# A change to a kernel

A Trainium2 kernel in raw Bass. Each change is traced through the code before it is run; then its result is given, and at the end why.

## The inputs

From the reference program:

~~~python
D_MODEL = 1024
BATCH = 1
SEQ = 512
DEPTH = 1
GDN_HEADS = 4
GDN_HEAD_DIM = 128
GDN_WIDTH = GDN_HEADS * GDN_HEAD_DIM
GDN_CONV = 4
GDN_CHUNK = 64
DIL_HEADS = 8
DIL_HEAD_DIM = 64
DIL_WIDTH = DIL_HEADS * DIL_HEAD_DIM
DIL_PATTERNS = ((128, 1), (512, 4), (2048, 16))
BAND_BLOCK = 128
MIX_WIDTH = GDN_WIDTH + DIL_WIDTH
IN_COLS = 3 * GDN_WIDTH + GDN_WIDTH + 2 * GDN_HEADS + 3 * DIL_WIDTH
D_FF = 2816
FFN_CONV = 3
EPS = 1e-6
DEPTH_2 = 2
GRID_W = 64
CTX_LEN = 256
EXPAND = 2
D_INNER = EXPAND * D_MODEL
HG_HEAD_DIM = 128
HG_HEADS = D_INNER // HG_HEAD_DIM
HG_STREAMS = 5
FT_GROUPS = 8
FT_GROUP_DIM = D_INNER // FT_GROUPS
CHUNK = 64
N_MIXERS = 2
N_HGRN = (DEPTH_2 + 1) // 2
N_FOURIER = DEPTH_2 // 2
_drawn_inputs = setup_inputs
def setup_inputs(seed=0):
    out = dict(first_inputs(seed))
    for name, value in second_inputs(seed + 1).items():
        if name != "x":
            out[name + "_2"] = value
    return out
def setup_inputs(seed=0):
    import zlib
    import numpy as np
    out = dict(_drawn_inputs(seed))
    spreads = {}
    factors = {'norm1_w': 3.5,
     'gdn_norm_w': 6.387,
     'norm2_w': 4.152,
     'final_norm_w': 2.822,
     'ctx_2': 8.0,
     'c_ctx_2': 8.0,
     'ada_b_2': 5.586,
     'norm_g_2': 3.419,
     'hg_lb_logits_2': 6.839,
     'hg_norm_g_2': 6.336}
    for name, (base, spread) in spreads.items():
        noise = np.random.default_rng([zlib.crc32(name.encode()), seed]).standard_normal(out[name].shape)
        drawn = base * np.exp(spread * noise) if base else spread * noise
        out[name] = __import__('jax').numpy.asarray(drawn.astype(out[name].dtype))
    for name, factor in factors.items():
        out[name] = (out[name] * factor).astype(out[name].dtype)
    return out
~~~

## The kernel

This version passes the check below. Parts that the changes do not touch are left out, as marked.

~~~python
from contextlib import ExitStack
import numpy as np
import concourse.bass as bass
from concourse import mybir
F32 = mybir.dt.float32
F32R = mybir.dt.float32r
U32 = mybir.dt.uint32
ALU = mybir.AluOpType
ACT = mybir.ActivationFunctionType
AX = mybir.AxisListType
P = 128
T = 512
# ... lines 13 to 23 left out
CT = 256
# ... lines 25 to 38 left out
NROWS = _at
NV = 3 * P
assert NROWS <= NV
BLOCKS = 12
SQ_ADDS = {1: 0, 2: 6, 3: 12, 5: 24, 6: 30}
SQ_SUMS = {1: 0, 2: 2, 3: 4, 5: 10, 6: 12}
def host_constants():
    i = np.arange(P)
    ident = np.eye(P)
    upper = (i[:, None] <= i[None, :]) * 1.0
    lev = []
    for h in [1, 2, 4, 8, 16, 32, 64]:
        same = (i[:, None] // (2 * h)) == (i[None, :] // (2 * h))
        first, second = (i // h) % 2 == 0, (i // h) % 2 == 1
        lev.append((same & first[:, None] & second[None, :]) * 1.0)
    cnt = []
    for dist in [3, 2, 1, 0]:
        d = i[:, None] - i[None, :] + dist * P
        cnt.append(((d >= 0) & (d <= 128)) * 1.0 + ((d >= 0) & (d % 4 == 0)) + ((d >= 0) & (d % 16 == 0)))
    cnt = np.concatenate(cnt, 1)
    neg = np.where(cnt > 0, 0.0, -1e30)
    cf = np.concatenate([ident, upper] + lev + [cnt, neg], 1).astype(np.float32)
    m = [np.eye(P)]
    for h in [1, 2, 4, 8, 16, 32, 64]:
        same = (i[:, None] // (2 * h)) == (i[None, :] // (2 * h))
        m.append(same & ((i[:, None] // h) % 2 != (i[None, :] // h) % 2))
    hm = np.stack(m, 1).astype(np.uint32)
    hc = np.stack([hm[i, :INNER, B * (i // B) + q] for q in range(B)], 2).astype(np.uint32)
    c = np.arange(GDIM)
    turn = 2 * np.pi * (np.outer(c, c) % GDIM) / GDIM
    dch = np.concatenate([np.cos(turn), np.sin(turn)], 1).astype(np.float32)
    t = np.arange(T)
    u = np.arange(T // 2 + 1)
    s = 1.0 / np.sqrt(T * GDIM)
    dtok = (s * np.concatenate([np.cos(2 * np.pi * (np.outer(t, u) % T) / T),
                                np.sin(2 * np.pi * (np.outer(t, u[1:-1]) % T) / T)], 1)).astype(np.float32)
    pick = np.zeros((P, 2), np.float32)
    pick[np.arange(4) * 32, 0] = pick[np.arange(4) * 32 + 1, 1] = 1.0
    return {"cf": cf, "hm": hm, "hc": hc, "dch": dch, "dtok": dtok, "pick": pick}
def make_units():
    units, tiles = [], []
    def add(w, rows, col, x, start=True, stop=True, ctx=False, back=0):
        if start:
            tiles.append([])
        tile = len(tiles) - 1 - back
        tiles[tile].append(sum(u["lin"] for u in units))
# ... lines 85 to 99 stand in the diff
        for s in range(5):
            add("hg_w_in", (0, 8), s * E_IN + hd * P, "h", ctx=s in (1, 2, 3))
    for n in range(EARLY):
        add("hg_w_out", (0, 8), n * P, "h", stop=False)
    for n in range(EARLY):
        add("hg_w_out", (8, 8), n * P, "g", start=False, back=EARLY - 1 - n)
    for n in range(EARLY, KT):
        add("hg_w_out", (0, 8), n * P, "h", stop=False)
        add("hg_w_out", (8, 8), n * P, "g", start=False)
    for half in range(2):
        for gi in range(4 * half, 4 * half + 4):
            for part in range(2):
                for c in range(2):
                    add("ft_w_in", (0, 8), part * E_IN + (2 * gi + c) * P, "f" if part == 0 else "h")
        for n in range(KT):
            add("ft_w_out", (8 * half, 8), n * P, "g")
    lin = 0
    seen = [0] * NST
    for n, u in enumerate(units):
        u["slot"], u["load"] = n % NST, n // NST
        if u["lin"]:
            u["lin_no"] = lin
            lin += 1
    return units, tiles
def view(ap, dims, off=0):
    return bass.AP(tensor=ap.tensor, offset=ap.offset + off, ap=[list(ap.ap[0])] + [list(x) for x in dims])
def build(nc, d, out, upto=99, debug=None):
    units, tiles = make_units()
    lin_units = [u for u in units if u["lin"]]
    n_lin = len(lin_units)
    ctx = ExitStack()
    with ctx:
        sems = {}
        def S(name):
            if name not in sems:
                sems[name] = ctx.enter_context(nc.semaphore("s_" + name))
            return sems[name]
        base = 16640
        assert nc.sbuf_base <= base
        def at(name, kib, shape, dt=F32):
            size = int(np.prod(shape[1:])) * 4
            assert base + kib * 1024 + size <= 229360, name
            return nc.alloc_sbuf_tensor_at(name, shape, dt, offset=int(base + kib * 1024))
# ... lines 143 to 151 left out
        V = at("V", 120, [P, NV])
# ... lines 153 to 165 left out
        raw = at("raw", A0 + 56, [P, 2, T + 8])
# ... lines 167 to 215 left out
        craw = at("craw", W0, [P, KT, CT])
        ctxtok = at("ctxtok", W0 + 8, [P, 2, D])
        dtok = at("dtok", A0, [P, TT, T])
        dch = at("dch", A0 + 8, [P, 2, 2 * GDIM])
        uT = at("uT", A0 + 12, [P, 2, T])
        zs = at("zs", A0 + 16, [P, 2, T])
        x2tok = at("x2tok", A0 + 20, [P, TT, D])
        zsg = at("zsg", A0 + 20, [P, 2, T])
        qsn = at("qsn", A0 + 24, [P, 2, T])
        yf = at("yf", A0 + 28, [P, 2, T])
        yg = at("yg", A0 + 32, [P, 2, T])
        ftmp = at("ftmp", A0 + 36, [P, 2, T])
        fh = at("fh", A0 + 42, [P, KT, T], F32R)
        fl = at("fl", A0 + 58, [P, KT, T], F32R)
        otok = at("otok", A0 + 42, [P, TT, D])
        xg = at("xg", A0 + 58, [P, KT, T])
        rscol = small[:, 240:244]
        sscol, r1col = small[:, 244:248], small[:, 192:196]
        bank = [ctx.enter_context(nc.psum_tensor(f"bank{i}", [P, 512], F32)) for i in range(8)]
        mcol = bank[7][:, 2 * P:2 * P + 96]
        def vcol(name, i=0):
            c = ROWS[name][0] + i
            return V[:, c:c + 1]
        def head_square(h):
            return (sq, hf)[h // 2][:, h % 2, :]
        halfeps = small[:, 0:1]
        eps2 = small[:, 3:4]
        pick = small[:, 1:3]
        ada = small[:, 32:128]
        lb, oml = small[:, 128:160], small[:, 160:192]
        acoef = small[:, 192:240]
        beta, ggc, gcc, egc, kec = (gs[:, 16 * i:16 * i + 16] for i in range(5))
        ab = gs[:, 80:96]
        t1, t2 = gs[:, 96:128], gs[:, 128:160]
        mx, nmx, den, rden = gs[:, 160:192], gs[:, 192:224], gs[:, 224:256], gs[:, 256:288]
        block = ctx.enter_context(nc.Block())
        def raw_view(u):
            return view(stage[:, u["slot"], 0, 0:1], [[2 * P, 4], [1, 2 * P]])
        def tile_last(t):
            return tiles[t][-1]
        def behind(t):
            return tiles[t][1:] if T_HO <= t < T_HO + EARLY else tiles[t]
        FIRST = {}
        for t_no in range(len(tiles)):
# ... lines 260 to 266 stand in the diff
        def high_no(l):
            return l + 1 - sum(w < l for w in whole_units)
        def whole(k):
            return hw[:, k, :]
        HF = {2: 0, 3: 1, 4: 2}
        ffn_tiles = []
        t_no = T_UP
        for r in ROUND:
            ffn_tiles.append((t_no, t_no + 2 * len(r)))
            t_no += 2 * len(r) + KT
        ft_tiles = [T_FT, T_FT + 16 + KT]
        def shift(l, s):
            return lambda k: ada[:, (24 * l + k) * 2 + s:(24 * l + k) * 2 + s + 1]
        def gate(l):
            return lambda k: ada[:, (24 * l + 16 + k) * 2:(24 * l + 16 + k) * 2 + 1]
        def coef(i):
            return lambda k: acoef[:, 8 * i + k:8 * i + k + 1]
        @block.sync
        def _(sp):
            for a in range(TT):
                sp.dma_start(xtok[:, a, :], d["x"][0, a * P:(a + 1) * P, :]).then_inc(S("x_in%d" % a), 16)
            sp.dma_start(ident[:], d["cf"][:, 0:P]).then_inc(S("ident_in"), 16)
            weights = {"w_in": d["w_in"][0], "w_out": d["w_out"][0], "w_up": d["w_up"][0], "w_down": d["w_down"][0],
                       "hg_w_in": d["hg_w_in_2"][0], "hg_w_out": d["hg_w_out_2"][0],
                       "ft_w_in": d["ft_w_in_2"][0], "ft_w_out": d["ft_w_out_2"][0]}
            def load(u):
                k0, nk = u["rows"]
                if u["w"] == "ada_w":
                    sp.dma_start(raw_view(u), d["ada_w_2"][u["layer"]][k0 * P:(k0 + nk) * P, u["col"]:u["col"] + 2 * P].rearrange(
                        "(k p) c -> p k c", p=P)).then_inc(S(f"stage_in{u['slot']}"), 16)
                    return
                w = weights[u["w"]]
                sp.dma_start(stage[:, u["slot"], 0:nk, :],
                             w[k0 * P:(k0 + nk) * P, u["col"]:u["col"] + P].rearrange("(k p) c -> p k c", p=P)
                             ).then_inc(S(f"stage_in{u['slot']}"), 16)
            for u in units[:NST]:
                load(u)
            sp.dma_start(cst[:, 0:P], d["cf"][:, P:2 * P]).then_inc(S("cst_in"), 16)
            sp.dma_start(gmask[:], d["hm"][:, 1:8, :]).then_inc(S("cst_in"), 16)
            sp.dma_start(dcnt[:], d["cf"][:, 9 * P:13 * P]).then_inc(S("cst_in"), 16)
            sp.dma_start(dneg[:], d["cf"][:, 13 * P:17 * P]).then_inc(S("cst_in"), 16)
            sp.dma_start(pick, d["pick"]).then_inc(S("cst_in"), 16)
            sp.dma_start(t1[0:1, 0:4], d["a_log"]).then_inc(S("cst_in"), 16)
            sp.dma_start(t1[0:1, 4:8], d["dt_bias"]).then_inc(S("cst_in"), 16)
            sp.dma_start(w8[:], d["w_in"][0, :, O_BA:O_BA + 8].rearrange("(k p) c -> p k c", p=P)).then_inc(S("cst_in"), 16)
            for u in units[NST:]:
                sp.wait_ge(S(f"stage_free{u['slot']}"), u["load"])
                if u["lin"] and u["tile"] == T_UP and u["start"]:
                    sp.wait_ge(S("pv_done"), DH_N // 2)
                    sp.dma_start(ctxtok[:], d["ctx_2"][0].rearrange("(a p) c -> p a c", p=P)).then_inc(S("late_in"), 16)
                if u["lin"] and u["tile"] == T_HG and u["start"]:
                    sp.wait_ge(S("flo"), FT)
                    sp.dma_start(hmask[:], d["hc"]).then_inc(S("late_in"), 16)
                if u["lin"] and u["tile"] == T_HO + 4 and u["start"]:
                    sp.wait_ge(S("y_lo"), HG)
                    sp.dma_start(dtok[:], d["dtok"].rearrange("(a p) c -> p a c", p=P)).then_inc(S("late_in"), 16)
                    sp.dma_start(dch[:], d["dch"].rearrange("(a p) c -> p a c", p=P)).then_inc(S("late_in"), 16)
                load(u)
            for a in (0, 2, 1, 3):
                if a < 2:
                    sp.wait_ge(S("x_final"), KT + 2 + a)
                else:
                    sp.wait_ge(S("out_ready"), KT + a - 2)
                sp.dma_start(out[0, a * P:(a + 1) * P, :], otok[:, a, :]).then_inc(S("stored"), 16)
            sp.wait_ge(S("stored"), 64)
        class Own:
            def __init__(self, eng, chain):
                self.eng, self.chain, self.n, self.past = eng, chain, {}, []
            def __call__(self, ins, name=None, value=None):
                name = name or self.chain
                self.n[name] = value or self.n.get(name, 0) + 1
                ins.then_inc(S(name), 1)
                self.past = self.past[-3:] + [(name, self.n[name])]
            def settle(self, back=0):
                name, value = self.past[-1 - back]
                self.eng.wait_ge(S(name), value)
        def evac_name(t):
            return f"evac{t % NLIN}"
        @block.tensor
        def _(pe):
            pos = [0]
            def unit(u, first_x=None, between=iter(()), ks=None, slots=(1, 5)):
                slot, nk = u["slot"], u["rows"][1]
                if not u["lin"]:
# ... lines 351 to 356 stand in the diff
                    w = raw_view(u)
                    for k in range(4):
                        mm = pe.matmul(bank[7][32 * k:32 * k + 32, 0:2 * P], silp[:, 4 * kh + k, :], w[:, k, :],
                                       start=(kh == 0), stop=(kh == 1))
                    mm.then_inc(S(f"stage_free{slot}"), 1)
                    return
                l, t = u["lin_no"], u["tile"]
                xh, xl = {"h": (hh, hl), "g": (gh, gl), "f": (fh, fl)}[u["x"]]
                pe.wait_ge(S(f"stage_free{slot}"), u["load"] + 1)
                if u["start"] and t >= NLIN:
                    pe.wait_ge(S(evac_name(t)), t // NLIN)
                s = l % NSPLIT
                ks = ks or list(range(nk))
                for k in ks:
                    if callable(first_x):
                        first_x(u, k)
                    elif first_x:
                        pe.wait_ge(S(first_x[0]), first_x[1] + k + 1)
                    a, b = u["start"] and k == ks[0], u["stop"] and k == ks[-1]
                    pe.matmul(bank[t % NLIN][:], wh[:, s, k, :], xh[:, k, :], start=a, stop=False)
                    pe.matmul(bank[t % NLIN][:], wh[:, s, k, :], xl[:, k, :], start=False, stop=False)
                    mm = pe.matmul(bank[t % NLIN][:], wl[:, s, k, :], xh[:, k, :], start=False, stop=b)
                    if k in slots:
                        next(between, None)
                if u["ctx"]:
                    next(between, None)
                    ci = 3 * ((t - T_HG) // 5) + (t - T_HG) % 5 - 1
                    half = [0, CT, 0][ci % 3]
                    if ci == 0:
                        pe.wait_ge(S("ada1"), 1)
                    if ci:
                        pe.wait_ge(S("cevac"), ci)
                    for k in range(nk):
                        a, b = k == 0, k == nk - 1
                        o = bank[7][:, half:half + CT]
                        pe.matmul(o, wh[:, s, k, :], ch[:, k, :], start=a, stop=False)
                        pe.matmul(o, wh[:, s, k, :], cl[:, k, :], start=False, stop=False)
                        mm = pe.matmul(o, wl[:, s, k, :], ch[:, k, :], start=False, stop=b)
                mm.then_inc(S("unit_done"), 1)
            def mod_columns(j):
                pe.wait_ge(S("mod_ev"), j + 1)
                for i in range(2):
                    c = 2 * P + 2 * (2 * j + i)
                    mm = pe.matmul(bank[7][:, c:c + 2], modrow[:, j % 2, i * P:(i + 1) * P], pick, start=True, stop=True)
                mm.then_inc(S("mod_mm"), 1)
            def whole_tile(t):
                u = units[pos[0]]
# ... lines 404 to 411 left out
            def units_to(tile, first_x=None, between=iter(())):
                while True:
                    u = units[pos[0]]
# ... lines 415 to 443 left out
            def first_products(k):
                u = units[0]
# ... lines 446 to 456 left out
            for a in range(3):
                n = min(P, NROWS - a * P)
                mm = pe.transpose(bank[4][:, a * P:a * P + n], rowsT[0:n, a, :], ident[0:n, 0:n])
            mm.then_inc(S("rows_T"), 1)
# ... lines 461 to 539 left out
            def modulation(step):
                if step - 1 in MOD_STEP:
                    mod_columns(MOD_STEP[step - 1])
                if step in MOD_STEP:
                    for _ in range(2):
                        unit(units[pos[0]])
# ... lines 546 to 637 left out
                if c < TT - 1:
                    for h in range(4):
                        mm = pe.matmul(bank[5][:, h * P:(h + 1) * P], G["kend"][:, h, :], G["u"][:, h, :], start=True, stop=True)
                    mm.then_inc(S("ds"), 1)
                if c < TT - 1:
                    scores(n + 1)
                modulation(n)
            attention_tail(32)
            modulation(32)
            weigh(3)
            assert units[pos[0]]["lin"]
            for h in range(4):
                pe.wait_ge(S("l2_sq"), 9 + h)
                pe.matmul(bank[3 + h][:], ones[:], head_square(h), start=True, stop=True).then_inc(S("l2_sum"), 1)
            first = units[pos[0]:pos[0] + 2]
            pe.wait_ge(S("ob_lo"), 4)
            for u in first:
                assert u["w"] == "w_out"
                w, o = u["lin_no"] % NSPLIT, bank[u["tile"] % NLIN]
                pe.wait_ge(S(f"stage_free{u['slot']}"), u["load"] + 1)
                pe.wait_ge(S(evac_name(u["tile"])), u["tile"] // NLIN)
                for k in range(4, KT):
                    pe.matmul(o[:], wh[:, w, k, :], gh[:, k, :], start=(k == 4), stop=False)
                    pe.matmul(o[:], wh[:, w, k, :], gl[:, k, :], start=False, stop=False)
                    pe.matmul(o[:], wl[:, w, k, :], gh[:, k, :], start=False, stop=False)
            for k in range(4):
                pe.wait_ge(S("oa_lo"), k + 1)
                for u in first:
                    w, o = u["lin_no"] % NSPLIT, bank[u["tile"] % NLIN]
                    pe.matmul(o[:], wh[:, w, k, :], gh[:, k, :], start=False, stop=False)
                    pe.matmul(o[:], wh[:, w, k, :], gl[:, k, :], start=False, stop=False)
                    mm = pe.matmul(o[:], wl[:, w, k, :], gh[:, k, :], start=False, stop=(k == 3))
                    if k == 3:
                        mm.then_inc(S("unit_done"), 1)
            pos[0] += 2
            for n in range(2, KT):
                units_to(T_OUT + n)
            for part in range(2):
                sum_of(1, part)
            pairs = 0
            for r, (t0, t1_) in enumerate(ffn_tiles):
                for j in range(len(ROUND[r])):
                    if r == 0 and j == 0:
# ... lines 681 to 686 stand in the diff
                            pe.wait_ge(S("late_in"), 16)
                        if j >= 2:
                            pe.wait_ge(S("cx_ev"), j - 1)
                        for a in range(2):
                            mm = pe.transpose(bank[4 + j % 2][:, a * P:(a + 1) * P], ctxtok[:, a, j * P:(j + 1) * P], ident[:])
                        mm.then_inc(S("cx_T"), 1)
                if r < 2:
                    units_to(t1_, ("flo", pairs))
                    if r == 1:
                        for part in range(2):
                            sum_of(2, part, CT)
                    units_to(t1_ + KT - 1)
                else:
                    for n in range(KT):
                        units_to(t1_ + n, ("flo", pairs) if n == 0 else None)
                    double_sum()
                pairs += len(ROUND[r])
            def turn_values(h):
                tv = T_HG + 5 * h + 3
                pe.wait_ge(S(evac_name(tv)), tv // NLIN + 1)
                if h:
                    pe.wait_ge(S("osq"), h)
                    pe.wait_ge(S("y_pre"), h)
                for a in range(TT):
                    mm = pe.transpose(bank[6][:, a * P:(a + 1) * P], vT[:, a * P:(a + 1) * P], ident[:])
                mm.then_inc(S("b6"), 1)
                if h:
                    pe.wait_ge(S("st_ev"), 2 * h)
                pe.wait_ge(S("kq_rdy"), h + 1)
                for a in range(4):
                    mm = pe.transpose(bank[5][:, a * P:(a + 1) * P], kcx[:, a // 2, (a % 2) * P:(a % 2 + 1) * P], ident[:])
                mm.then_inc(S("b6"), 1)
                for a in range(2):
                    mm = pe.transpose(bank[4][:, a * P:(a + 1) * P], vcT[:, 0, a * P:(a + 1) * P], ident[:])
                mm.then_inc(S("b6"), 1)
            def context_state(h):
                pe.wait_ge(S("b6e"), 4 * h + 3)
                for dr in range(2):
                    for a in range(2):
                        mm = pe.matmul(bank[6][:, dr * P:(dr + 1) * P], ctok[:, 0, (2 * dr + a) * P:(2 * dr + a + 1) * P],
                                       st2[:, CT + a * P:CT + (a + 1) * P], start=(a == 0), stop=(a == 1))
                mm.then_inc(S("b6"), 1)
            def level(h, li):
# ... lines 730 to 814 left out
            for h in range(HG + 1):
# ... lines 816 to 825 left out
                else:
                    next(steps, None)
                    for n in range(EARLY):
                        unit(units[pos[0]], heads_in if n == 0 else None, steps, slots=range(KT))
# ... lines 830 to 840 left out
            for n in range(KT):
                t = T_HO + n
                for _ in range(1 if n < EARLY else 2):
                    unit(units[pos[0]], heads_in if n == 0 else None)
# ... lines 845 to 901 left out
            assert pos[0] == len(units)
# ... lines 903 to 910 left out
        def _(act):
            do = Own(act, "act_chain")
            A = nc.scalar
            def high(l):
                if l >= n_lin or l in whole_units:
                    return
                u = lin_units[l]
                act.wait_ge(S(f"stage_in{u['slot']}"), 16 * (u["load"] + 1))
                if l >= NSPLIT:
                    act.wait_ge(S("unit_done"), l - NSPLIT + 1)
                nk = u["rows"][1]
                do(A.activation(wh[:, l % NSPLIT, 0:nk, :], stage[:, u["slot"], 0:nk, :], ACT.Copy), "hi_ready")
            def highs_behind(t):
                for l in behind(t):
                    if l + NSPLIT < tiles[T_OUT][0] or l >= tiles[T_OUT][0]:
                        high(l + NSPLIT)
# ... lines 927 to 964 left out
                    act.wait_ge(S("l2_sum"), n + 1)
                    if n >= 2:
                        act.wait_ge(S("l2_done"), n - 1)
                    do(A.activation(hf[:, n % 2, :], bank[4 + n % 2][:], ACT.Ln, scale=eps_scale, bias=halfeps), "l2_ln")
                between()
                for n in (i, i + 1):
                    act.wait_ge(S("l2_ln"), n + 1)
                    do(A.activation(hf[:, n % 2, :], hf[:, n % 2, :], ACT.Exp, scale=-0.5), "l2_rs")
            def col_square(i, src):
                if i >= 2:
                    act.wait_ge(S("l2_sum"), i - 1)
                do(A.activation(sq[:, i % 2, :], src, ACT.Square), "l2_sq")
            def mod_rows(j):
                u = raw_last[j]
                act.wait_ge(S(f"stage_free{u['slot']}"), u["load"] + 1)
                if j >= 2:
                    act.wait_ge(S("mod_mm"), j - 1)
                do(A.activation(modrow[:, j % 2, :], bank[7][:, 0:2 * P], ACT.Copy), "mod_ev")
            def rows_in(name, src):
                r0, n = ROWS[name]
                done = 0
                while done < n:
                    a = r0 + done
                    k = min(n - done, P - a % P)
                    act.dma_start(rowsT[a % P:a % P + k, a // P, :], src[done:done + k, :]).then_inc(S("rows_in"), 16)
                    rows_in.count += 16
                    done += k
            rows_in.count = 0
            rows_in("norm1", d["norm1_w"].rearrange("a (k p) -> (a k) p", p=P))
            rows_in("norm2", d["norm2_w"].rearrange("a (k p) -> (a k) p", p=P))
            rows_in("final1", d["final_norm_w"].rearrange("(k p) -> k p", p=P))
            rows_in("conv", d["conv_qkv_w"].rearrange("a i (k p) -> (a i k) p", p=P))
            rows_in("gdn_norm", d["gdn_norm_w"])
            rows_in("hg_norm", d["hg_norm_g_2"])
            rows_in("norm_g", d["norm_g_2"].rearrange("a (k p) -> (a k) p", p=P))
            rows_in("final_g", d["final_g_2"].rearrange("(k p) -> k p", p=P))
            lbl = d["hg_lb_logits_2"].rearrange("l s (k p) -> l (s k) p", p=P)
            rows_in("lb0", lbl[0])
            rows_in("lb1", lbl[1])
            rows_in("ada_b", d["ada_b_2"].rearrange("a (k p) -> (a k) p", p=P))
            rows_in("c", d["c_2"].rearrange("a (k p) -> (a k) p", p=P))
            rows_in("c_ctx", d["c_ctx_2"].rearrange("(k p) -> k p", p=P))
            rows_in("ffn_conv", d["ffn_conv_w"].rearrange("a i (k p) -> (a i k) p", p=P))
# ... lines 1008 to 1016 stand in the diff
            do(A.activation(r1col, r1col, ACT.Exp, scale=-0.5), "rs_ready")
# ... lines 1018 to 1023 stand in the diff
                if k in (3, 7):
                    high(1 if k == 3 else 2)
            act.wait_ge(S("set_dve"), 5)
            do(A.activation(lb, lb, ACT.Exp))
            do(A.activation(oml, oml, ACT.Exp), "lb_exp")
            def silu_conv(t):
                act.wait_ge(S("conv_done"), t + 1)
                do(A.activation(qkv[:, t, :], hf[:, t % 2, :], ACT.Silu), "silu_done")
            act.wait_ge(S("set_dve"), 3)
            do(A.activation(silp[:, :, 0], V[:, ROWS["c"][0]:ROWS["c"][0] + 8], ACT.Silu), "silc_ready")
            do(A.activation(silp[:, :, 1], V[:, ROWS["c_ctx"][0]:ROWS["c_ctx"][0] + 8], ACT.Silu), "silc_ready")
            def square_pair(i, last):
                if i < last:
                    for n in (i, i + 1):
                        col_square(n, qkv[:, n, :])
            for t in range(28):
                finish_tile(t)
                if t < 12:
                    if t == 0:
                        act.wait_ge(S("set_dve"), 6)
                    if t >= 2:
                        act.wait_ge(S("conv_done"), t - 1)
                    evac(t, A.activation(raw[:, t % 2, 3:3 + T], bank[t % NLIN][:], ACT.Copy))
                elif t < 16:
                    evac(t, A.activation(zT[:, t - 12, :], bank[t % NLIN][:], ACT.Silu))
                else:
                    evac(t, A.activation(bqkv[:, t - 16, :], bank[t % NLIN][:], ACT.Copy))
                if 1 <= t <= 12:
                    silu_conv(t - 1)
                if t == 15:
                    act.wait_ge(S("silu_done"), 12)
                    square_pair(0, 8)
                if t in range(16, 24, 2):
                    col_roots(t - 16, 1.0, lambda: square_pair(t - 14, 8))
                if t == 14:
                    act.wait_ge(S("cst_in"), 8 * 16)
                    do(A.activation(w8h[:], w8[:], ACT.Copy), "gate_act")
                if t == 23:
                    act.wait_ge(S("gate_pe"), 1)
                    do(A.activation(rs[0:8, :], bank[3][0:8, :], ACT.Copy), "gate_act")
                if t == 24:
                    act.wait_ge(S("gate_pe"), 2)
                    b3 = bank[3][:, 0:32].rearrange("p (a c) -> p a c", c=8)
# ... lines 1067 to 1102 left out
            def modulated(n):
                if n in MOD_STEP:
                    mod_rows(MOD_STEP[n])
# ... lines 1106 to 1122 left out
                    attention_tail(8 * c + l)
                    weights(8 * c + l)
                    modulated(8 * c + l)
                act.wait_ge(S("uw"), c + 1)
                do(A.activation(G["u"][:], heads4(bank[6]), ACT.Copy))
                do(A.activation(G["wkT"][:], heads4(bank[5]), ACT.Copy), "uwe")
                attention_tail(8 * c + 7)
                weights(8 * c + 7)
                act.wait_ge(S("o"), c + 1)
                do(A.activation(oT[:, :, tok], heads4(bank[4]), ACT.Copy), "o_ev")
                if c == TT - 1:
                    do.settle()
                    for h in range(4):
                        do(A.activation(head_square(h), oT[:, h, :], ACT.Square), "l2_sq")
                modulated(8 * c + 7)
            attention_tail(32)
            pair_high(3)
            high(tiles[T_OUT][0])
            for h in range(4):
                act.wait_ge(S("l2_sum"), 9 + h)
                do(A.activation(head_square(h), bank[3 + h][:], ACT.Ln, scale=1.0 / P, bias=halfeps), "l2_ln")
            high(tiles[T_OUT][0] + 1)
            for h in range(4):
                act.wait_ge(S("l2_ln"), 9 + h)
                do(A.activation(head_square(h), head_square(h), ACT.Exp, scale=-0.5), "l2_rs")
            high(tiles[T_OUT][0] + 2)
            for h in range(4):
                act.wait_ge(S("oa"), h + 1)
                do(A.activation(gh[:, h, :], oT[:, h, :], ACT.Copy), "oa_hi")
            residual_tiles(T_OUT, 1)
            root(rs, bank[3], value=SQ_SUMS[2])
            for k in range(KT):
                act.wait_ge(S("x_whole"), k + 1)
                do(A.activation(hh[:, k, :], whole(k), ACT.Copy), "hh_ready")
            highs_behind(T_OUT + KT - 1)
            p = 0
            for r, (t0, t1_) in enumerate(ffn_tiles):
                for j in range(len(ROUND[r])):
                    for half in range(2):
                        t = t0 + 2 * j + half
                        finish_tile(t)
                        if p == 0:
                            act.wait_ge(S("fraw_zero"), 1)
# ... lines 1166 to 1171 stand in the diff
                    do(A.activation(gh[:, j, :], facc[:, 2 * (p % 2) + 1, :], ACT.Copy), "fhi")
                    p += 1
                    if r == 1:
                        act.wait_ge(S("cx_T"), j + 1)
                        do(A.activation(craw[:, j, :], bank[4 + j % 2][:, 0:CT], ACT.Copy), "cx_ev")
                        square_of(2, j, craw[:, j, :], "cx_ev", j + 1, CT)
                if r == 2:
                    residual_tiles(t1_, 3)
                    break
                for n in range(KT):
                    finish_tile(t1_ + n)
                    if r == 1 and n == 0:
                        root(rs, bank[3], CT, value=SQ_SUMS[3])
                    if r == 1:
                        split_high(2, ch, CT, shift(0, 1), n)
            root(rs2, bank[4], value=SQ_SUMS[5] - 2, bias=eps2)
            for k in range(KT):
                act.wait_ge(S("hf_ready"), KT * HF[3] + k + 1)
                do(A.activation(whole(k), whole(k), ACT.Identity, bias=shift(0, 0)(k)), "x_whole")
            highs_behind(T_HG - 1)
            for k in range(KT):
                act.wait_ge(S("x_whole"), KT + k + 1)
                do(A.activation(hh[:, k, :], whole(k), ACT.Copy), "hh_ready")
            root(rs, bank[3], value=SQ_SUMS[5])
            def aux_early(g):
                act.wait_ge(S("b6"), 4 * g + 1)
                do(A.activation(vt[:], bank[6][:], ACT.Copy), "b6e")
                act.wait_ge(S("b6"), 4 * g + 2)
                do(A.activation(ctok[:, 0, :], bank[5][:], ACT.Copy), "b6e")
                act.wait_ge(S("b6"), 4 * g + 3)
                do(A.activation(st2[:, CT:2 * CT], bank[4][:, 0:CT], ACT.Copy), "b6e")
            def aux_states(g):
                act.wait_ge(S("b6"), 4 * g + 4)
                do(A.activation(view(ST[:, 0, 0, 0:1], [[7 * P, 2], [1, P]]), bank[6][:, 0:CT].rearrange("p (d c) -> p d c", c=P),
                                ACT.Copy), "b6e")
            def place_keys(g, dr):
                act.wait_ge(S("lv_mm"), STEPS * g + 9 + dr)
                do(A.activation(KC[:, dr, 0:3 * P], bank[5 - dr][:, 0:3 * P], ACT.Copy), "ke_ev")
            def place_scores(g):
                act.wait_ge(S("lv_mm"), STEPS * g + 8)
                if g:
                    act.wait_ge(S("o_mm"), g)
                do(A.activation(MT[:], bank[4][:].rearrange("p (a c) -> p a c", c=P), ACT.Copy), "mt_ev")
# ... lines 1215 to 1235 left out
            for h in range(HG + 1):
# ... lines 1237 to 1272 left out
                if h == HG:
                    for l in range(tiles[T_HO][0], tiles[T_HO][0] + EARLY):
                        high(l + NSPLIT)
# ... lines 1276 to 1358 left out
        def _(dve):
# ... lines 1360 to 1428 left out
            dve.wait_ge(S("V_ready"), 1)
# ... lines 1430 to 1435 left out
            L0 = V[:, ROWS["lb0"][0]:ROWS["lb0"][0] + 32]
            L1 = V[:, ROWS["lb1"][0]:ROWS["lb1"][0] + 32]
# ... lines 1438 to 1451 left out
            do(X.memset(raw[:, :, 0:3], 0.0), "set_dve")
            for t in range(12):
# ... lines 1454 to 1460 left out
                a, r = hf[:, t % 2, :], raw[:, t % 2, :]
# ... lines 1462 to 1556 left out
                for l in range(1, 7):
                    attention_tail(8 * c + l)
                    front(8 * c + l)
                    mask = view(gmask[:, l, :], [[0, 4], [1, P]])
                    if l < 6:
                        dve.wait_ge(S("XA"), 5 * c + l)
                        do(X.copy_predicated(G["xx"][:], mask, b4), "xx_upd")
                    dve.wait_ge(S("XX"), 6 * c + l)
                    if l < 6:
                        do(X.copy_predicated(G["xt"][:], mask, b5), "x_upd")
                    else:
                        do(X.tensor_copy(G["xt"][0:64, :, 64:P], b5[0:64, :, 64:P]), "x_upd")
                attention_tail(8 * c + 7)
                front(8 * c + 7)
                dve.wait_ge(S("uwe"), c + 1)
                if c:
                    dve.wait_ge(S("PS"), c)
                    do(X.tensor_tensor(G["u"][:], G["u"][:], bank[3][:].rearrange("p (h c) -> p h c", c=P), ALU.subtract), "u")
                else:
                    do(X.tensor_copy(small[:, 250:251], small[:, 0:1]), "u")
                if c < TT - 1:
                    dve.wait_ge(S("ds"), c + 1)
                    if c == 0:
                        do(X.tensor_copy(G["st"][:], b5), "st_upd")
                    else:
                        for h in range(4):
                            do(X.scalar_tensor_tensor(G["st"][:, h, :], G["st"][:, h, :], G["eg"][:, h, P - 1:P],
                                                      bank[5][:, h * P:(h + 1) * P], ALU.mult, ALU.add),
                               "st_upd" if h == 3 else None)
            attention_tail(32)
            pair_low(3)
            for l in range(tiles[T_OUT][0], tiles[T_OUT][0] + 2):
                weight_low(l)
            def delta_low(h):
                dve.wait_ge(S("oa_hi"), h + 1)
                do(X.tensor_tensor(gl[:, h, :], oT[:, h, :], gh[:, h, :].bitcast(F32), ALU.subtract), "oa_lo")
            for i in range(8, 12):
                h = i - 8
                dve.wait_ge(S("l2_rs"), i + 1)
                do(X.scalar_tensor_tensor(oT[:, h, :], oT[:, h, :], vcol("gdn_norm"), head_square(h), ALU.mult, ALU.mult), "l2_done")
                do.settle()
                do(X.tensor_tensor(oT[:, h, :], oT[:, h, :], zT[:, h, :], ALU.mult), "oa")
                if h:
                    delta_low(h - 1)
# ... lines 1601 to 1607 stand in the diff
            def coefficients(i, l, s):
                g0 = ROWS["norm_g"][0] + 8 * l
                do(X.scalar_tensor_tensor(acoef[:, 8 * i:8 * i + 8], view(ada, [[2, 8]], (24 * l + 8) * 2 + s), 1.0, V[:, g0:g0 + 8],
                                          ALU.add, ALU.mult))
            coefficients(0, 0, 0)
            coefficients(1, 0, 1)
            do.settle(1)
            do(X.tensor_tensor(acoef[:, 24:32], acoef[:, 0:8], V[:, ROWS["final1"][0]:ROWS["final1"][0] + KT], ALU.mult))
            do(X.memset(epsones[:], EPS))
            do(X.memset(eps2, EPS * EPS))
            do(X.memset(fraw[:, :, 0:2], 0.0), "fraw_zero")
            for n in range(KT):
                residual(T_OUT + n, n)
                running(1, n)
                if n < KT - 1:
                    weights_behind(T_OUT + n)
            dve.wait_ge(S("rs_ready"), 2)
            whole_norm(T_UP, lambda k: vcol("norm2", k), rs, "x_whole", 1)
            weights_behind(T_OUT + KT - 1)
            p = 0
            for r, (t0, t1_) in enumerate(ffn_tiles):
                for j in range(len(ROUND[r])):
                    for half in range(2):
                        t = t0 + 2 * j + half
                        jj = ROUND[r][j] + half * FT
                        weights_behind(t)
                        dve.wait_ge(S(evac_name(t)), t // NLIN + 1)
                        i = 2 * (p % 2) + half
                        a, w = facc[:, i, :], fraw[:, i, :]
                        do(X.tensor_scalar(a, w[:, 0:T], vcol("ffn_conv", jj), None, ALU.mult))
                        for k in range(1, 3):
                            do.settle()
                            do(X.scalar_tensor_tensor(a, w[:, k:k + T], vcol("ffn_conv", 2 * FT * k + jj), a, ALU.mult, ALU.add),
                               "fconv" if k == 2 else None)
                    dve.wait_ge(S("fsilu"), p + 1)
                    do.settle()
                    do(X.tensor_tensor(a, a, fg[:, p % 2, :], ALU.mult), "fprod")
                    dve.wait_ge(S("fhi"), p + 1)
                    do(X.tensor_tensor(gl[:, j, :], a, gh[:, j, :].bitcast(F32), ALU.subtract), "flo")
                    p += 1
                    if r == 1:
                        running(2, j - 1, CT)
                for n in range(KT):
# ... lines 1651 to 1672 left out
            dve.wait_ge(S("mod_mm"), 2 * BLOCKS)
            do(X.tensor_tensor(ada[:, 48:96:2], mcol[:, 48:96:2], V[:, bias + 24:bias + 48], ALU.add), "ada1")
# ... lines 1675 to 1916 left out
~~~

## The check

Each version is built for the chip and then run in the instruction-level simulator with its race detector on. The run must end, and the outputs must be finite and agree with the reference within bounds. A version can fail by a data race, a semaphore race, a deadlock, NaN or inf, wrong values, a read of memory that it has not written, or a refusal by the build. The simulator fills memory that was never written with NaN and refuses most reads of bytes that still belong to an earlier tile.

## Change 1, to the kernel above

~~~diff
--- before.py
+++ after.py
@@ -85,15 +85,19 @@
         units.append(dict(w=w, rows=rows, col=col, x=x, start=start, stop=stop, lin=True, tile=tile, ctx=ctx))
     raws = [dict(w="ada_w", layer=l, rows=(4 * kh, 4), col=j * 2 * P, lin=False, raw=(l * BLOCKS + j) * 2 + kh)
             for l in range(2) for j in range(BLOCKS) for kh in range(2)]
+    late = raws[24:]
     for t in range(28):
         add("w_in", (0, 8), t * P if t < 16 else O_B + (t - 16) * P, "h")
-    units.extend(raws)
+    units.extend(raws[:24])
     for n in range(KT):
         add("w_out", (0, 8), n * P, "g")
     for r in ROUND:
         for j in r:
             for half in range(2):
                 add("w_up", (0, 8), half * FF + j * P, "h")
+                if half == 0 and j:
+                    units.extend(late[:2])
+                    late = late[2:]
         for n in range(KT):
             add("w_down", (r[0], len(r)), n * P, "g")
     for hd in range(HG):
@@ -260,7 +264,7 @@
             u = lin_units[tiles[t_no][0]]
             FIRST.setdefault(u["w"], t_no)
         T_OUT, T_UP, T_HG, T_HO, T_FT = FIRST["w_out"], FIRST["w_up"], FIRST["hg_w_in"], FIRST["hg_w_out"], FIRST["ft_w_in"]
-        MOD_STEP = {1 + (4 * j) // 3: j for j in range(2 * BLOCKS)}
+        MOD_STEP = {2 + (8 * j) // 3: j for j in range(BLOCKS)}
         raw_last = {u["raw"] // 2: u for u in units if not u["lin"]}
         WHOLE = {t: i for i, t in enumerate((T_UP, T_HG))}
         whole_units = [tiles[t][0] for t in WHOLE]
@@ -351,6 +355,8 @@
                     j, kh = u["raw"] // 2, u["raw"] % 2
                     if u["raw"] == 0:
                         pe.wait_ge(S("silc_ready"), 2)
+                    if u["raw"] == 24:
+                        pe.wait_ge(S("ada0"), 1)
                     pe.wait_ge(S(f"stage_in{slot}"), 16 * (u["load"] + 1))
                     if kh == 0 and j:
                         pe.wait_ge(S("mod_ev"), j)
@@ -681,6 +687,8 @@
                         whole_tile(t0)
                     else:
                         units_to(t0 + 2 * j)
+                    if 2 <= pairs + j <= BLOCKS + 1:
+                        mod_columns(BLOCKS + pairs + j - 2)
                     units_to(t0 + 2 * j + 1, ("h_ready", KT) if r == 0 and j == 0 else None)
                     if r == 1:
                         if j == 0:
@@ -1008,9 +1016,6 @@
             assert rows_in.count == ROWS_LOADED
             act.wait_ge(S("set_dve"), 2)
             do(A.activation(small[:, 252:253], halfeps, ACT.Ln))
-            act.wait_ge(S("rows_T"), 1)
-            do(A.activation(V[:, 0:NROWS], bank[4][:, 0:NROWS], ACT.Copy), "V_ready")
-            high(0)
             act.wait_ge(S("ss_ready"), TT)
             do(A.activation(r1col, sscol, ACT.Ln, scale=1.0 / D, bias=halfeps))
             do.settle()
@@ -1018,6 +1023,10 @@
             do.settle()
             for a in (2, 3):
                 do(A.activation(xn[:, a, :], xtok[:, a, :], ACT.Copy, scale=r1col[:, a:a + 1]), "xn_act")
+            act.wait_ge(S("rows_T"), 1)
+            do(A.activation(V[:, 0:NROWS], bank[4][:, 0:NROWS], ACT.Copy), "V_ready")
+            high(0)
+            act.wait_ge(S("V_ready"), 1)
             for k in range(KT):
                 act.wait_ge(S("xn_T"), k + 1)
                 do(A.activation(hh[:, k, :], bank[[3, 5, 6, 7][k % 4]][:], ACT.Copy, scale=vcol("norm1", k)), "hh_ready")
@@ -1166,6 +1175,8 @@
                         if p >= 2:
                             act.wait_ge(S("fconv"), 2 * p - 2)
                         evac(t, A.activation(fraw[:, 2 * (p % 2) + half, 2:2 + T], bank[t % NLIN][:], ACT.Copy))
+                    if 1 <= p <= BLOCKS:
+                        mod_rows(BLOCKS + p - 1)
                     act.wait_ge(S("fconv"), 2 * p + 1)
                     do(A.activation(fg[:, p % 2, :], facc[:, 2 * (p % 2), :], ACT.Silu), "fsilu")
                     act.wait_ge(S("fprod"), p + 1)
@@ -1601,7 +1612,7 @@
             delta_low(3)
             weight_low(tiles[T_OUT][0] + 2)
             bias = ROWS["ada_b"][0]
-            dve.wait_ge(S("mod_mm"), 2 * BLOCKS)
+            dve.wait_ge(S("mod_mm"), BLOCKS)
             do(X.tensor_tensor(ada[:, 0:48:2], mcol[:, 0:48:2], V[:, bias:bias + 24], ALU.add))
             do(X.tensor_tensor(ada[:, 1:32:2], mcol[:, 1:32:2], V[:, bias:bias + 16], ALU.add), "ada0")
             do.settle()
~~~

### Trace

1. The hunks, in order.
- `make_units`: the raws are cut into `raws[:24]` (after `w_in`) and `late` (24 units, two after each half-0 `w_up` unit with `j` nonzero). This touches unit order, `slot`, `load`, and `stage`.
- `MOD_STEP`: 12 entries in place of 24.
- PE `unit`: raw 24 waits on `ada0`; bank 7.
- PE FFN loop: `mod_columns(BLOCKS + pairs + j - 2)`; `modrow`, bank 7, `mod_mm`.
- ACT start: the copy to `V` and `high(0)` move after the `xn` copies, with a new wait on `V_ready`.
- ACT FFN loop: `mod_rows(BLOCKS + p - 1)`; bank 7, `modrow`, `mod_ev`.
- DVE: the `mod_mm` wait falls from 24 to 12.

2. Unit order. `raws` runs layer, block, kh, so `raws[:24]` is blocks 0 to 11 and `late` is blocks 12 to 23. `late[:2]` holds kh 0 and 1 of one block. With `FT` = 2816/128 = 22 pairs, the nonzero `j` number 21, and 12 are needed, so none is left over. `add` computes the lin number by `sum(u["lin"] for u in units)`, which raws do not alter. `slot` and `load` are set from the final order, and `raw_last` is keyed by `raw // 2`, whose last entry is kh 1. If `ROUND` lists 0..21 in order, block 12 stands in pair 1 and block 23 in pair 12. The `ROUND` line is left out.

3. Does `units_to` run a raw unit? Its body is left out after `u = units[pos[0]]`. `unit` takes the raw branch by `if not u["lin"]`, so the instruction emission exists; the loop's test cannot be checked.

4. `MOD_STEP`: j = 0..11 gives 2, 4, 7, 10, 12, 15, 18, 20, 23, 26, 28, 31. Modulo 8 these are 2, 4 or 7. ACT calls `modulated(8 * c + l)` inside a loop over l and `modulated(8 * c + 7)`. PE calls `modulation(n)` and finally `modulation(32)`. Step 31 runs the raws of block 11, and step 32 has 31 in the table, so `mod_columns(11)` is issued. The old table never used a multiple of 4, so is step 4 reached? The middle of the printed loop is l = 4 on DVE (`range(1, 7)`); the ACT range line is hidden but indexes the same `8 * c + l`. After that, `assert units[pos[0]]["lin"]` agrees with 24 raws consumed.

5. DVE at `ada0`: it reads `mcol[:, 0:48:2]` and `mcol[:, 1:32:2]`. `mod_columns(j)` writes columns 4j to 4j+3 of `mcol`, so blocks 0 to 11 fill 0..47. `mod_mm` reaches 12 exactly after block 11. All bytes read are written. The later wait for `2 * BLOCKS` before `mcol[:, 48:96:2]` is unchanged, and it covers blocks 12 to 23.

6. Can PE touch bank 7 while DVE reads it? The Trainium skill's PSUM page makes a write and a read in one bank and quadrant a collision even at other columns. Raw 24 is the first bank 7 write after block 11, and it waits `S("ada0"), 1`, signalled by the second reader. The first reader is ahead on the same strict FIFO Vector queue. `mod_columns(12)` comes after raw 25 on PE. At the other end, context products wait `S("ada1"), 1`. This closes.

7. FFN handshake, first trips. Pair 1: PE does half 0, raws 24 and 25, and half 1. Raw 24 waits `mod_ev` 12, given by `mod_rows(11)`. ACT at p = 1 evacuates both halves, then runs `mod_rows(12)`: it waits for `stage_free` of raw 25 and `mod_mm` 11, then raises `mod_ev` to 13. Pair 2: PE half 0, `mod_columns(12)` waits `mod_ev` 13; raw 26 (block 13) waits `mod_ev` 13. ACT p = 2: `mod_rows(13)` waits `mod_mm` 12. Pair 3: `mod_columns(13)` waits 14, and ACT `mod_rows(14)` waits `mod_mm` 13, given by block 12 in pair 2.

8. Middle and last. Pair 7: `mod_columns(17)` waits 18, from ACT p = 6; block 18's raws wait 18 too. Pair 12: `mod_columns(22)`, raws of block 23, `mod_rows(23)`. Pair 13: `mod_columns(23)` waits 24. The bounds 2..13 and 1..12 match, and `mod_mm` ends at 24.

9. Could `mod_columns` split a raw accumulation? Both use bank 7 with `start=True`, and the skill's PSUM page says `first_mm` clears bits across the whole bank in the quadrants. kh 0 and kh 1 are adjacent in `units`, and `mod_columns` lies between calls of `units_to`. Whether the raws run at the end of one call or the start of the next, both stand together, unless that loop stops between them. `mcol` data survives, since only bits are cleared.

10. Bank 7 in the FFN otherwise: `cx_T` uses `bank[4 + j % 2]`, roots read banks 3 and 4, and `w_up` tiles use `bank[t % NLIN]`. With `NLIN` hidden, the separate uses of banks 3 to 7 indicate three. No printed FFN line uses bank 7.

11. Is there a circular wait through stage slots? ACT may do `high(l + NSPLIT)` before the evacuation of tile l's successor. The prologue highs suggest `NSPLIT` = 3. From half 1 of pair j, unit offsets are A' 1, raws 2 and 3, B' 4, A'' 5. Fetching A'' needs offset 5 − NST freed. With NST = 4 that is A', freed by weight splitting. NST = 3 would need a raw of block j + 12, which waits for an ACT copy issued later. From half 0, the third lin unit is at offset 7; with NST = 4 it needs offset 3, and the raws before it wait only for `mod_rows` of the previous pair. NST is hidden; four or more closes this.

12. ACT start. `rows_T` is issued on PE before the hidden code, and `bank[4]` is not among the `xn_T` banks `[3, 5, 6, 7]`. ACT now waits `ss_ready` before producing `V_ready`. Does DVE produce `ss_ready` before its `dve.wait_ge(S("V_ready"), 1)`? The preceding DVE lines are left out; the printed lines after the wait read `lb0` and `lb1`, which are preparation that follows naturally. The new `act.wait_ge(S("V_ready"), 1)` closes the ACT read of `vcol("norm1", k)`. `high(0)` is still ahead of `high(1)`, so `hi_ready` order holds.

13. Lifetime of `silp`, `modrow` and `pick`. All are now read in the FFN. `pick` is `small[:, 1:3]`, and no printed line overwrites it. The addresses of `silp` and `modrow` are left out, so an overlap with `facc`, `fraw` or `gl` can neither be shown nor excluded. A reuse there would give a refused read or a race.

14. `ctxtok` and `hmask` loads keep their tile conditions. T_UP's load still follows the same eight `w_out` units, so its slot lead is unchanged in kind.

15. Weighing: no printed line fails. The riskiest new access is PE's raw 24 write into bank 7 beside the DVE read of `mcol`, closed by `pe.wait_ge(S("ada0"), 1)`. The remaining doubts are hidden: the lifetimes of `modrow` and `silp` first, then the DVE order at the start and the slot count. The forecast is a pass.

Verdict before the run: it passes the check (chance of passing: 75 in 100).

### Result

The version passed the check. It also gave the right result on a Trainium2 chip.

## Why change 1 passed

A near version failed with a data race:

~~~text
RaceCondition: Single-core race (core 0)
READ(V_58) without proper synchronization with prior op WRITE(V_58) which is Activation instruction #22, but this READ is only synchronized with Activation instructions through #21.
Prior Instruction I-13738 : ACT Activation wait:S[s_rows_T]>=1 out=[dt.float32@V_58_set:[[384, 128], [1, 358]]] in=[dt.float32@bank4_set:[[512, 128], [1, 358]], 0, 1, 0] func=ActivationFunctionType.Copy  update:S[s_V_ready]++1
[cut]
~~~

From that version to this one:

~~~diff
--- before.py
+++ after.py
@@ -1027,4 +1027,5 @@
             do(A.activation(V[:, 0:NROWS], bank[4][:, 0:NROWS], ACT.Copy), "V_ready")
             high(0)
+            act.wait_ge(S("V_ready"), 1)
             for k in range(KT):
                 act.wait_ge(S("xn_T"), k + 1)
~~~

The place most easily broken is the moved copy into `V`. After the change it stands on ACT directly before the loop that reads `vcol("norm1", k)` as `scale`, with only `high(0)` between them. ACT writes `V` and ACT reads it, but the Trainium skill's VectorE page says that a same-engine read-after-write is not safe without a semaphore, and reports a ScalarE accumulator output read stale when the next op used it as its `scale` operand.

The line that keeps it right is `act.wait_ge(S("V_ready"), 1)`, which waits on the increment attached to the copy itself. The near version lacks exactly that line. Its message names the prior write as the ACT Copy from `bank4` into `V_58`, 358 columns wide, updating `s_V_ready`, and a read of `V_58` synchronised with Activation instructions only through #21, while the write is #22. The reading instruction is cut from the message; the first `hh_ready` activation is the likely one.

Before the change, the copy stood earlier, with the `r1col` and `xn` activations and two settles between it and the loop. A settle on a later ACT increment likely covered the copy.

The FFN handshake also closes: raw 24 waits for `ada0` before writing bank 7, and `mod_mm` still reaches 24 before `ada1` is formed.

The trace in hindsight. The forecast was right. Step 12 decided it: it named the new `V_ready` wait as what covers the ACT read of `V`, though step 15 ranked the bank 7 write as the riskier access. Steps 3, 11 and 13 rested on left-out lines: the loop of `units_to`, the values of `NST` and `NSPLIT`, and the addresses of `silp` and `modrow`. Step 2 assumed that `ROUND` runs in order, step 4 that ACT's loop reaches 4, and step 10 that `NLIN` is three. The pass settles that the doubts cause no failure in the simulated schedule, including the start order of `ss_ready` and `V_ready`; the chip run gave the right result.

To carry over. When a producer is moved next to its reader on the same ScalarE queue, check that something still orders the reader after the producer, such as a wait on the producer's own semaphore increment or on that of a later activation on the same queue, or an explicit drain between them, since waits that formerly stood between them may have supplied the order.
